# A change to a kernel

A Trainium2 kernel in Tile. Each change is traced through the code before it is run; then its result is given, and at the end why.

## The inputs

From the reference program:

~~~python
D_MODEL = 1024
BATCH = 1
SEQ = 1024
DEPTH = 2
GRID_W = 64
CTX_LEN = 256
HEAD_DIM = 64
SWA_HEADS = 6
SWA_KV_HEADS = 2
WINDOW = 128
GLB_HEADS = 6
GLB_KV_HEADS = 2
MLA_HEADS = 4
MLA_NOPE_DIM = 64
MLA_ROPE_DIM = 32
MLA_V_DIM = 64
MLA_Q_RANK = 256
MLA_KV_RANK = 128
MIX_WIDTH = (SWA_HEADS + GLB_HEADS) * HEAD_DIM + MLA_HEADS * MLA_V_DIM
BLOCK = 128
ROPE_THETA = 10000.0
N_EXPERTS = 16
N_GROUPS = 4
EXPERTS_PER_GROUP = N_EXPERTS // N_GROUPS
TOPK_GROUPS = 1
GROUP_SCORE_TOPK = 2
TOP_K = 2
D_EXPERT = 512
D_SHARED = 512
MOE_BLOCK = 128
EPS = 1e-6
NEG_INF = -1e30
IN_SPLIT_SIZES = (SWA_HEADS * HEAD_DIM, SWA_KV_HEADS * HEAD_DIM, SWA_KV_HEADS * HEAD_DIM,
                  GLB_HEADS * HEAD_DIM, GLB_KV_HEADS * HEAD_DIM, GLB_KV_HEADS * HEAD_DIM,
                  MLA_Q_RANK, MLA_KV_RANK, MLA_ROPE_DIM)
IN_WIDTH = sum(IN_SPLIT_SIZES)
IN_SPLIT_POINTS = tuple(int(p) for p in np.cumsum(IN_SPLIT_SIZES)[:-1])
_drawn_inputs = setup_inputs
def setup_inputs(seed: int = 0) -> dict:
    key = jax.random.key(seed)
    ks = jax.random.split(key, 26)
    L, D, E = DEPTH, D_MODEL, N_EXPERTS
    def nrm(k, shape, s):
        return jax.random.normal(k, shape, jnp.float32) * s
    return {
        "x": nrm(ks[0], (BATCH, SEQ, D), 1.0),
        "c": nrm(ks[1], (BATCH, D), 1.0),
        "ctx": nrm(ks[2], (BATCH, CTX_LEN, D), 1.0),
        "c_ctx": nrm(ks[3], (D,), 1.0),
        "w_mod": nrm(ks[4], (L, D, 6 * D), 0.5 * D ** -0.5),
        "b_mod": nrm(ks[5], (L, 6 * D), 0.02),
        "norm_mix_g": 1.0 + nrm(ks[6], (L, D), 0.1),
        "norm_ffn_g": 1.0 + nrm(ks[7], (L, D), 0.1),
        "w_in": nrm(ks[8], (L, D, IN_WIDTH), D ** -0.5),
        "w_out": nrm(ks[9], (L, MIX_WIDTH, D), MIX_WIDTH ** -0.5),
        "swa_sink": nrm(ks[10], (L, SWA_HEADS), 0.5),
        "glb_q_gain": 1.0 + nrm(ks[11], (L, HEAD_DIM), 0.1),
        "glb_k_gain": 1.0 + nrm(ks[12], (L, HEAD_DIM), 0.1),
        "mla_q_gain": 1.0 + nrm(ks[13], (L, MLA_Q_RANK), 0.1),
        "mla_w_uq": nrm(ks[14], (L, MLA_Q_RANK, MLA_HEADS * (MLA_NOPE_DIM + MLA_ROPE_DIM)), MLA_Q_RANK ** -0.5),
        "mla_kv_gain": 1.0 + nrm(ks[15], (L, MLA_KV_RANK), 0.1),
        "mla_w_ukv": nrm(ks[16], (L, MLA_KV_RANK, MLA_HEADS * (MLA_NOPE_DIM + MLA_V_DIM)), MLA_KV_RANK ** -0.5),
        "router_w": nrm(ks[17], (D, E), D ** -0.5),
        "router_bias": nrm(ks[18], (E,), 0.01),
        "exp_w_gate": nrm(ks[19], (L, E, D, D_EXPERT), D ** -0.5),
        "exp_w_up": nrm(ks[20], (L, E, D, D_EXPERT), D ** -0.5),
        "exp_w_down": nrm(ks[21], (L, E, D_EXPERT, D), D_EXPERT ** -0.5),
        "shr_w_gate": nrm(ks[22], (L, D, D_SHARED), D ** -0.5),
        "shr_w_up": nrm(ks[23], (L, D, D_SHARED), D ** -0.5),
        "shr_w_down": nrm(ks[24], (L, D_SHARED, D), D_SHARED ** -0.5),
        "final_norm_g": 1.0 + nrm(ks[25], (D,), 0.1),
    }
def setup_inputs(seed=0):
    import zlib
    import numpy as np
    out = dict(_drawn_inputs(seed))
    spreads = {}
    factors = {'swa_sink': 8.0, 'glb_q_gain': 5.028, 'glb_k_gain': 6.778, 'mla_q_gain': 4.125}
    for name, (base, spread) in spreads.items():
        noise = np.random.default_rng([zlib.crc32(name.encode()), seed]).standard_normal(out[name].shape)
        drawn = base * np.exp(spread * noise) if base else spread * noise
        out[name] = __import__('jax').numpy.asarray(drawn.astype(out[name].dtype))
    for name, factor in factors.items():
        out[name] = (out[name] * factor).astype(out[name].dtype)
    return out
~~~

## The kernel

This version passes the check below. Parts that the changes do not touch are left out, as marked.

~~~python
import heapq
from contextlib import ExitStack
import numpy as np
import concourse.bass as bass
import concourse.tile as tile
from concourse import mybir
F32 = mybir.dt.float32
F32R = mybir.dt.float32r
BF16 = mybir.dt.bfloat16
I32 = mybir.dt.int32
AF = mybir.ActivationFunctionType
OP = mybir.AluOpType
AX = mybir.AxisListType
ET = mybir.EngineType
PSUM = bass.MemoryType.PSUM
DRAM = bass.MemoryType.DRAM
P = 128
D = 1024
KD = D // P
DEPTH = 2
NB = 10
NCB = 2
# ... lines 23 to 30 stand in the diff
EPS = 1e-6
NEG = -1e30
MLA_SCALE = 96.0 ** -0.5
BUFS = dict(s=3, c=2, tp=3, P=10, pt=4, py=1, yt=1, sm=2, st=8, K=2, Q=2, V=2)
SPAN = (6.5, 12.8, 14.6)
PRI = {"step": 1.0, "max": 0.6, "exp": 3.0, "norm": 6.0, "lag": 3.0, "hi": 0.5, "lo": 1.0, "pv": 2.2, "low": 0.3, "out": 0.5}
HEADS = ([*range(16)], [*range(16)])
WO_LOAD = 100.0
WO_POOL = (2, 3)
WOUT = {"start": 25.0, "block": 11.6, "load": 14.0, "y": 8.0, "trans": 6.0}
# ... lines 41 to 47 stand in the diff
MW = 256
_CONST = (("ident", 128), ("rot", 1536), ("mask", 640),
          ("tok", NB), ("iota", E), ("key16", E), ("key4", 4), ("lev", 8), ("blk", OVF + 1), ("none", 256), ("tri", 128), ("sel", 2))
COFF, _o = {}, 0
for _n, _w in _CONST:
    COFF[_n] = (_o, _o + _w)
    _o += _w
CW = _o
def host_consts():
# ... lines 57 to 59 left out
    c["tri"] = (i[:, None] < i[None, :]) * 1.0
    sel = np.zeros((128, 2))
    for j in range(4):
        sel[32 * j, 0] = 1.0
        sel[32 * j + 1, 1] = 1.0
    c["sel"] = sel
# ... lines 66 to 69 left out
    c["tok"] = i[:, None] + 128.0 * np.arange(NB)[None, :]
# ... lines 71 to 75 left out
    c["none"] = np.tile(np.stack([T + i, 0 * i], 1).reshape(-1), (128, 1))
# ... lines 77 to 92 left out
class Plan:
    def __init__(self, room):
        self.room, self.ops, self.taken = dict(room), [], dict.fromkeys(room, 0)
    def add(self, eng, dur, run, at, after=(), take=(), give=()):
# ... lines 97 to 102 left out
    def order(self):
# ... lines 104 to 117 left out
        while len(order) < len(self.ops) or events:
            for eng, q in ready.items():
                wait = []
                while q and (eng is None or idle[eng] <= now):
# ... lines 122 to 131 left out
                    end = idle[eng] = now + o["dur"]
# ... lines 133 to 139 left out
            while events and events[0][0] <= now + 1e-9:
                _, _, what, i = heapq.heappop(events)
# ... lines 142 to 153 left out
    def run(self):
# ... lines 155 to 157 left out
class Net:
    def __init__(self, tc, I, out, dbg=None):
        self.tc, self.nc, self.I, self.out, self.dbg = tc, tc.nc, I, out, dbg or {}
        self.es = ExitStack()
    def pool(self, es, name, bufs=1, space=None, **kw):
# ... lines 163 to 166 left out
        return es.enter_context(self.tc.tile_pool(name=name, bufs=bufs, **kw))
    def t(self, pool, tag, shape, dt=F32, bufs=None):
        kw = {} if bufs is None else {"bufs": bufs}
        return pool.tile(list(shape), dt, name=tag, tag=tag, **kw)
    def split(self, hi, lo, src, eng=None):
        self.nc.scalar.copy(hi, src)
        (eng or self.nc.vector).tensor_tensor(lo, src, hi.bitcast(F32), op=OP.subtract)
    def mm3(self, ps, ah, al, bh, bl, start, stop):
        mm = self.nc.tensor.matmul
        mm(ps, ah, bh, start=start, stop=False)
        mm(ps, ah, bl, start=False, stop=False)
        mm(ps, al, bh, start=False, stop=stop)
# ... lines 179 to 185 left out
    def const(self, pool, first, last, q=None):
        a, b = COFF[first][0], COFF[last][1]
        t = self.t(pool, "c_" + first, [P, b - a])
        (q or self.nc.sync).dma_start(t[:], self.I["consts"][:, a:b])
        for n, (x, y) in COFF.items():
            if a <= x and y <= b:
                self.c[n] = t[:, x - a:y - a]
        return t
    def setup(self):
        nc, I = self.nc, self.I
        es = self.es
        self.cp = self.pool(es, "consts")
        self.dr = self.pool(es, "scratch", space=DRAM)
        self.rtp = self.pool(es, "rtp")
        self.sc = self.t(self.rtp, "sc", [P, NB, E])
        cp = self.cp
        self.c = {}
        self.const(cp, "ident", "ident")
        self.early = ExitStack()
        ep = self.pool(self.early, "early")
        tes = ExitStack()
        tp = self.pool(tes, "once")
        c2 = self.const(tp, "tri", "sel")
        self.ident = self.c["ident"]
        self.mhalf = self.t(cp, "mhalf", [P, 1])
        nc.vector.memset(self.mhalf[:], -0.5)
        self.sel = self.t(ep, "selr", [P, 2], F32R)
        nc.scalar.copy(self.sel[:], c2[:, 128:130])
        self.trib = self.t(cp, "trib", [P, P], BF16)
        nc.scalar.copy(self.trib[:], c2[:, 0:128])
        self.oneb = self.t(cp, "oneb", [P, P], BF16)
        nc.vector.memset(self.oneb[:], 1.0)
        self.scT = self.t(ep, "scT", [P, KD, 32])
        nc.vector.memset(self.scT[:], 0.0)
        craw = self.t(tp, "craw", [P, 2, KD])
        nc.scalar.dma_start(craw[:, 0], I["c"].rearrange("o (k p) -> p (o k)", p=P))
        nc.scalar.dma_start(craw[:, 1], I["c_ctx"].rearrange("(k p) -> p k", p=P))
        nc.scalar.activation(self.scT[:, :, 0], craw[:, 0], AF.Silu)
        nc.scalar.activation(self.scT[:, :, 1], craw[:, 1], AF.Silu)
        self.rw = self.t(cp, "rw", [P, KD, 32], F32R)
        rraw = self.t(tp, "rraw", [P, KD, E])
        nc.scalar.dma_start(rraw[:], I["router_w"].rearrange("(k p) e -> p k e", p=P))
        self.split(self.rw[:, :, 0:E], self.rw[:, :, E:2 * E], rraw[:])
        tes.close()
        self.rb = self.t(cp, "rb", [P, E])
        nc.scalar.dma_start(self.rb[:], I["router_bias"].partition_broadcast(P))
        self.mod = [[self.dr.tile([2, D], F32, name=f"mod{l}_{s}", tag=f"mod{l}_{s}") for s in range(6)]
# ... lines 233 to 236 left out
        for l in range(DEPTH):
            self.S.append(dict(
                q=d(f"q{l}", [2, 6, P, T]), k=d(f"k{l}", [2, 2, P, T]),
                v=d(f"v{l}", [8, P, NB, P]), mq=d(f"mq{l}", [2, 4, 96, T]), mk=d(f"mk{l}", [2, 4, 96, T]),
                x=[d(f"x{l}_{b}", [P, D], F32) for b in range(NB)],
                h2=self.h2, f=d(f"f{l}", [T + P, D]), tok=d(f"tok{l}", [NSLOT, 2], F32)))
    def mod_steps(self, pool, ps, l, c0, wtile, q):
        nc, I = self.nc, self.I
        W = MW
        st = {}
        def load(z):
            w = st[z] = wtile()
            nc.sync.dma_start(w[:], I["w_mod"][l, z * 512:(z + 1) * 512, c0:c0 + W].rearrange("(k p) n -> p k n", p=P))
        def first():
# ... lines 251 to 256 left out
        def second():
            m2, hl = ps("m2"), st["hl"]
            nc.tensor.matmul(m2[0:2, 0:W], self.sel[:], hl[:, 0], start=True, stop=False)
            nc.tensor.matmul(m2[0:2, 0:W], self.sel[:], hl[:, 1], start=False, stop=True)
            row = self.t(pool, "mrow", [2, 2, W], bufs=2)
            q.dma_start(row[:, 0], I["b_mod"][l, c0:c0 + W].partition_broadcast(2))
            seg, at = divmod(c0, D)
            if seg in (1, 4):
                g = I["norm_mix_g" if seg == 1 else "norm_ffn_g"][l, at:at + W]
                q.dma_start(row[:, 1], g.partition_broadcast(2))
            nc.vector.tensor_tensor(row[:, 0], m2[0:2, 0:W], row[:, 0], op=OP.add)
            if seg in (1, 4):
                nc.vector.scalar_tensor_tensor(row[:, 0], row[:, 0], 1.0, row[:, 1], op0=OP.add, op1=OP.mult)
            q.dma_start(self.mod[l][seg][:, at:at + W], row[:, 0])
        return load, first, second
    def first_mods(self, pool, hp, ps, st, w_load, w_split):
        nc, I = self.nc, self.I
        W, n = MW, D // MW
        A, B = st["A"], st["B"] = self.t(hp, "A", [P, D]), self.t(hp, "B", [P, D])
# ... lines 276 to 284 left out
        def load():
            if len(ld) == len(todo):
                w_load()
                return w_load()
            seg, at = todo[len(ld)]
            c0 = seg * D + at
            w = self.t(pool, "wmod", [P, KD, W], bufs=3)
            src = I["w_mod"][0, :, c0:c0 + W].rearrange("(k p) n -> p k n", p=P)
            nc.sync.dma_start(w[:, 0:4], src[:, 0:4])
            nc.sync.dma_start(w[:, 4:8], src[:, 4:8])
            ld.append(w)
        def first(i):
# ... lines 297 to 328 left out
    def mrow(self, pool, tag, l, seg, s, bufs=1):
# ... lines 330 to 343 left out
            tp = ps(self, "tp", [P, 4, P])
# ... lines 345 to 348 left out
    def gather(self, pool, l, b, bufs=1, q=None):
# ... lines 350 to 357 left out
    def prefetch(self, l):
        nc = self.nc
        pool = self.pool(self.pre_es, "pre", side="right")
        if l == DEPTH - 1:
            rows = {"fg": self.I["final_norm_g"]}
        else:
            rows = {"gate": self.mod[l][5][1, :], "A": self.mod[l + 1][1][1, :], "B": self.mod[l + 1][0][1, :]}
            t = self.pre[0] = self.t(pool, "x0", [P, D])
            nc.sync.dma_start(t[:], self.S[l]["x"][0])
        for n, r in rows.items():
            t = self.pre[n] = self.t(pool, n, [P, D])
            nc.sync.dma_start(t[:], r.partition_broadcast(P))
# ... lines 370 to 379 left out
        nc.vector.tensor_tensor(out, src, cb, op=OP.mult)
# ... lines 381 to 385 left out
    def projections(self, l, es):
        nc, I, tc = self.nc, self.I, self.tc
        S = self.S[l]
        pp = self.pool(es, "qkvp", space=PSUM)
        PSB = {"tp": 2, "qkv": 4, "aux": 2}
        ps = lambda s, tag, shape: s.t(pp, tag, shape, bufs=PSB[tag])
        wp = self.pool(es, "qkvw")
        rp = self.pool(es, "qkvr")
        hp = self.pool(es, "qkvh")
        psm = lambda tag: self.t(pp, {"m1": "tp", "m2": "aux"}[tag], [P, 512], bufs=2)
        st = {}
        wh, wl, raw, split = {}, {}, [], []
# ... lines 398 to 419 left out
        def w_split(n):
            while len(split) < min(n + 1, NW):
# ... lines 422 to 424 left out
                hi = self.t(wq if i else wp, f"wh{i}", [P, w], F32R)
                lo = slot((i - 1) % 9, F32R)
# ... lines 427 to 439 left out
        def fetch(b):
            lat = b >= NCB
            s = 0 if lat else 1
            if l and b == 0:
                st.update(self.pre)
            if b == NCB:
                if l:
                    st["gate"] = self.mrow(hp, "gate", l - 1, 5, s)
                st["A"] = self.mrow(hp, "A", l, 1, s)
                st["B"] = self.mrow(hp, "B", l, 0, s)
            if l == 0:
                x = self.t(hp, "x", [P, D], bufs=1)
                src = I["x"][0, (b - NCB) * P:(b - NCB + 1) * P] if lat else I["ctx"][0, b * P:(b + 1) * P]
                nc.scalar.dma_start(x[:], src)
                return x, st["A"], st["B"]
            return (*self.gather(hp, l - 1, b, q=nc.scalar if b == 1 else nc.sync), st["gate"], st["A"], st["B"])
        first = fetch(0)
# ... lines 457 to 466 left out
        def fronts(b, f):
            x, A, B = f[0], f[-2], f[-1]
# ... lines 469 to 472 left out
            def two():
                if l:
                    nc.vector.tensor_tensor(x[:], x[:], f[1][:], op=OP.add)
                    if b >= NCB:
                        nc.sync.dma_start(S["x"][b], x[:])
                d["h"] = f[1] if l else self.t(hp, "h", [P, D], bufs=1)
                d["r"] = self.norm_r(hp, x[:], d["h"])
            def three():
                self.norm_mod(x[:], d["r"], A[:], B[:], d["h"])
            hT = [None, None]
            def trans(g):
                t = hT[g] = self.t(hp, f"hT{g}", [P, 2, 4, P], F32R, bufs=1)
                tp = ps(self, "tp", [P, 4, P])
# ... lines 486 to 490 left out
        def product(b, g, hT, half, pt=None):
# ... lines 492 to 508 left out
        def ahead(n):
            while done["load"] < min(n, 2 * nmods):
                mods[done["load"] // 2][0](done["load"] % 2)
                done["load"] += 1
# ... lines 513 to 523 left out
        with tc.manual_schedule(engines={ET.PE, ET.Activation, ET.DVE, ET.Pool}):
            hT, fr = fronts(0, first)
# ... lines 526 to 530 left out
            for b in range(NB + 1):
# ... lines 532 to 534 left out
                for i in range(8):
                    g, half = divmod(i, 2)
# ... lines 537 to 556 left out
                if b + 1 < NB:
                    hT = hT2
# ... lines 559 to 562 left out
    def block_qkv(self, hp, ps, l, b, mla_w, gq, gm):
# ... lines 564 to 573 left out
        lo = 256 if kv_only else 0
# ... lines 575 to 708 left out
        nc, I = self.nc, self.I
# ... lines 710 to 729 left out
    def latent_plan(self, plan, ap, pp, l, yT, sk, at, y, wo_load, wo_split):
# ... lines 731 to 734 left out
        def load(h, at):
            new = h % 3 == 0 or h >= 12
            L[h] = {}
            kq = lambda: self.load_head(l, h, L, l and h == heads[0])
            v = lambda: self.load_values(ap, l, h, L)
            kq = plan.add("DMA", 2.0 if not new else 5.0 if h < 12 else 5.5, kq, at, loads[heads[heads.index(h) - 1]] if h != heads[0] else [],
                          [("Q", 1)] + ([("K", 1)] if new else []))
            v = plan.add("DMA", 1.8 if new else 0.0, v, at, [kq], [("V", 1)] if new else [])
            loads[h] = kq, v
            users[h] = {"K": [], "V": []}
# ... lines 745 to 787 left out
        for k in range(4):
            ld = plan.add("Activation", 0.1, lambda k=k: wo_load(k), at - WO_LOAD, [mid])
            ld = plan.add(None, 10.0, None, 0.0, [ld])
            for j in range(2):
                hi, lo = wo_split(k, j)
# ... lines 793 to 804 left out
    def ctx_plan(self, plan, ap, pp, l, yT, sk):
        at, ends, py, y = 0.0, [], {}, []
        L = {}
        for g in range(3):
            heads = range(6 * g, min(6 * g + 6, 16))
            def load(g=g):
                L[g] = self.load_ctx(ap, l, g)
# ... lines 812 to 835 left out
    def load_head(self, l, h, L, first=False):
# ... lines 837 to 841 left out
        K = L[h]["K"] = self.t(self.kq, "K", [P, 2, T], F32R, bufs=BUFS["K"]) if new else L[h - 1]["K"]
        Q = L[h]["Q"] = self.t(self.kq, "Q", [P, 2, T], F32R, bufs=BUFS["Q"])
# ... lines 844 to 858 left out
    def load_values(self, ap, l, h, L):
# ... lines 860 to 862 left out
        V = L[h]["V"] = self.t(ap, "V", [P, NB, P], F32R, bufs=BUFS["V"])
        self.nc.sync.dma_start(V[:].bitcast(F32), self.S[l]["v"][h // 3 if h < 12 else h - 8])
    def load_ctx(self, ap, l, g, q=None):
# ... lines 866 to 868 left out
        K = flat(self.t(self.kq, "K", [P, 2, T], F32R, bufs=2))
        Q = flat(self.t(self.kq, "Q", [P, 2, T], F32R, bufs=2))
        V = flat(self.t(ap, "V", [P, NB, P], F32R, bufs=2))
        t = slice(0, CTX)
        if g < 2:
            nk = 2
            K = K[:, 0:4 * CTX].rearrange("p (v z t) -> p v z t", v=2, z=2)
            Q = Q[:, 0:6 * CTX].rearrange("p (h t) -> p h t", t=CTX)
# ... lines 877 to 883 left out
        else:
            nk = 4
            K = K[:, 0:8 * CTX].rearrange("p (v z t) -> p v z t", v=4, z=2)
            Q = Q[:, 0:8 * CTX].rearrange("p (v z t) -> p v z t", v=4, z=2)
# ... lines 888 to 890 left out
        V = V[:, 0:nk * CTX].rearrange("p (v b d) -> p v b d", v=nk, b=NCB)
        dma(V.bitcast(F32), S["v"][2 * g:2 * g + nk, :, 0:NCB].rearrange("v p b d -> p v b d"))
        return K, Q, V
    def ctx_head(self, ap, pp, yT, h, L, g, sk, py):
# ... lines 895 to 898 left out
        def score():
            K, Q, _ = L[g]
# ... lines 901 to 935 left out
        def hi():
            d["pt"] = self.t(ap, "pt", [P, 2, 4, P], F32R, bufs=BUFS["pt"])
            nc.scalar.copy(d["pt"][:, 0], d["tp"][:])
        def lo():
# ... lines 940 to 960 left out
    def softmax(self, ap, pp, l, h, qb, L, Pd, sk):
# ... lines 962 to 974 left out
        def product(dst, a, b):
            K, Q = L[h]["K"], L[h]["Q"]
# ... lines 977 to 1044 left out
    def pv_plan(self, plan, ap, pp, yT, h, r, L, load, Pd, norms, at, span):
# ... lines 1046 to 1062 left out
        def hi(i):
# ... lines 1064 to 1066 left out
        def lo(i):
            n = tiles[i][2] - tiles[i][1]
            pt = st[i]
            nc.vector.tensor_tensor(pt[:, 1, 0:n], st["tp", i][:, 0:n], pt[:, 0, 0:n].bitcast(F32), op=OP.subtract)
# ... lines 1071 to 1074 left out
            nc.tensor.matmul(st["py"][:, (a - q0) * P:(b - q0) * P], L[h]["V"][:, kb], st[i][:, z, 0:b - a],
                             start=(i == z == 0), stop=stop)
# ... lines 1077 to 1085 left out
        ts, pv = [], []
# ... lines 1087 to 1101 left out
    def wout_load(self, l, pool, kq):
        raw = [self.t(pool, f"wo{i}", [P, D]) for i in range(KD)]
        w = []
        hi = {}
        def load(k):
            for i in (2 * k, 2 * k + 1):
                self.nc.scalar.dma_start(raw[i][:], self.I["w_out"][l, i * P:(i + 1) * P])
        def split(k, j):
            i = 2 * k + j
            def high():
                if not j:
                    hi[k] = self.t(kq, "KQ"[k % 2], [P, 2, T], F32R, bufs=2)
                h = hi[k][:, j, 0:D]
                w.append((h, self.t(pool, f"wo{(i - 1) % (KD + 1)}", [P, D], F32R)))
                self.nc.scalar.copy(h, raw[i][:])
            def low():
                h, lo = w[i]
                (self.nc.gpsimd if k in WO_POOL else self.nc.vector).tensor_tensor(
                    lo[:], raw[i][:], h.bitcast(F32), op=OP.subtract)
            return high, low
        return w, load, split
    def wout_plan(self, plan, ap, pp, l, yT, w, at, y, wo):
        nc, I, S = self.nc, self.I, self.S[l]
        mm = nc.tensor.matmul
        rows, row_ops = {}, {}
        def row(n, seg, s, at, tag, after=()):
            def load():
                if tag == "V":
                    t = self.t(ap, "V", [P, NB, P], F32R, bufs=BUFS["V"])[:].rearrange("p a b -> p (a b)").bitcast(F32)
                elif tag == "yt":
                    t = self.t(ap, "yt", [P, 2, 512], bufs=BUFS["yt"])[:].rearrange("p a b -> p (a b)")
                elif tag == "P":
                    t = self.t(ap, "P", [P, T], bufs=BUFS["P"])[:]
                else:
                    t = self.t(self.wop, tag, [P, D])[:]
                rows[n, s] = t[:, 0:D]
                nc.sync.dma_start(rows[n, s], self.mod[l][seg][s, :].partition_broadcast(P))
# ... lines 1139 to 1152 left out
    def wout_block(self, plan, ap, pp, l, yT, w, b, at, y, wo, rows, row_ops, late):
        nc, I, S = self.nc, self.I, self.S[l]
# ... lines 1155 to 1157 left out
        tp = lambda: self.t(ap, "P", [P, T], bufs=BUFS["P"])[:, 0:D]
        def load():
            d["x"] = tp()
            if l == 0:
                src = I["x"][0, (b - NCB) * P:(b - NCB + 1) * P] if b >= NCB else I["ctx"][0, b * P:(b + 1) * P]
            else:
                src = S["x"][b]
            nc.sync.dma_start(d["x"], src)
# ... lines 1166 to 1170 left out
        def product(n, kp):
# ... lines 1172 to 1174 left out
            for k in (2 * kp, 2 * kp + 1):
                hi, lo = (x[:, n * 512:(n + 1) * 512] for x in w[k])
# ... lines 1177 to 1201 left out
                nc.tensor.transpose(d["tp", g][:, j], d["h"][:, k * P:(k + 1) * P], self.ident)
        def hi(g):
            d["hT", g] = self.t(ap, "pt", [P, 2, 4, P], F32R, bufs=BUFS["pt"])
            nc.scalar.copy(d["hT", g][:, 0], d["tp", g][:])
        def lo(g):
            nc.vector.tensor_tensor(d["hT", g][:, 1], d["tp", g][:], d["hT", g][:, 0].bitcast(F32), op=OP.subtract)
# ... lines 1208 to 1229 left out
        for n in range(2):
# ... lines 1231 to 1234 left out
            adds.append(plan.add("Pool", 1.15, lambda n=n: add(n), at + 5.2 * (n + 1), [g, ld], [], [("sm", g)]))
# ... lines 1236 to 1240 left out
        def rest(nxt):
            t = at + 11.0
            sx = plan.add("Pool", 1.04, store, t + 2.5, adds)
            sq = plan.add("Activation", 1.05, square, t, adds, [("P", 1), ("st", 1)])
            r = plan.add("DVE", 0.07, mean, t, [sq])
            r = plan.add("Pool", 0.46, root, t, [r])
            nm = plan.add("DVE", 2.5, norm, t + 1.0, [r, row_ops["A", s], row_ops["B", s]], [], [("st", sq)])
            plan.add(None, 2.0, None, 0.0, [nm, sx], [], [("P", ld)])
            sh = plan.add("Pool", 1.04, store_h, t + 4.0, [nm])
            los, tr = [], []
            for g in range(2):
                tr.append(plan.add("PE", 0.44, lambda g=g: trans(g), t + WOUT["trans"] + g, [nm], [("tp", 1)]))
                x = plan.add("Activation", 0.48, lambda g=g: hi(g), t + WOUT["trans"] + g, tr[-1:], [("pt", 1)])
                los.append(plan.add("DVE", 0.6, lambda g=g: lo(g), t + WOUT["trans"] + g, [x], [], [("tp", 1)]))
            plan.add(None, 2.0, None, 0.0, tr + [sh], [], [("P", sq)])
            t += WOUT["trans"] + 4.0
            rt = plan.add("PE", 0.9, router, t, los, [("c", 1)], [("pt", 2)])
            c = plan.add("Activation", 0.16, logits1, t, [rt], [("sm", 1)])
            x = plan.add("PE", 0.06, logits2, t, [c], [], [("sm", c)])
# ... lines 1260 to 1266 stand in the diff
        b0 = NCB if l == DEPTH - 1 else 0
        nb = NB - b0
        self.const(rt, "tok", "none")
        c = self.c
        sc = self.sc[:, b0:NB]
        T3 = lambda tag, *s: self.t(rt, tag, [P, *s])
        tt, ts = V.tensor_tensor, V.tensor_scalar
        red = lambda o, i, op: V.tensor_reduce(o, i, axis=AX.X, op=op)
        row = lambda ap, n: ap.rearrange("p (o e) -> p o e", o=1).to_broadcast([P, nb, n])
        bi = T3("bi", nb, E)
        tt(bi[:], sc, row(self.rb[:], E), op=OP.add)
        pr = T3("pr", (OVF + 1) * E)[:, 0:nb * 24].rearrange("p (b j) -> p b j", j=6)
        b4 = bi[:].rearrange("p b (g i) -> p (b g) i", i=4)
        tt(pr[:, :, 0:3], b4[:, :, 0:3], b4[:, :, 1:4], op=OP.add)
# ... lines 1281 to 1299 left out
        ts(pen[:], g1[:], 1.0, 1e30, op0=OP.subtract, op1=OP.mult)
# ... lines 1301 to 1303 left out
        V.scalar_tensor_tensor(mb[:], oh[0][:], -3e30, mb[:], op0=OP.mult, op1=OP.add)
# ... lines 1305 to 1311 left out
        V.reciprocal(m[:], m[:])
        if l == DEPTH - 1:
            V.tensor_copy(self.toki[:], c["tok"])
        tw = T3("tw", nb, 2, 2)
        for j in range(2):
            V.tensor_copy(tw[:, :, j, 0], c["tok"][:, b0:NB])
            tt(tw[:, :, j, 1], w[j][:], m[:], op=OP.mult)
        A = self.t(rt, "A", [P, nb, E], BF16)
        tt(A[:], oh[0][:], oh[1][:], op=OP.add)
        yield
        p1 = ps(self, "tp", [P, nb, E])
        nc.tensor.matmul(p1[:], self.trib[:], A[:], start=True, stop=True)
        p2 = ps(self, "tp", [P, nb, E])
        nc.tensor.matmul(p2[:], self.oneb[:], A[:], start=True, stop=True)
        rk = T3("rk", nb, E)
        V.tensor_copy(rk[:], p1[:])
        cum = T3("cum", nb + 1, E)
        V.memset(cum[:, 0], 0.0)
        for b in range(nb):
            tt(cum[:, b + 1], p2[:, b], cum[:, b], op=OP.add)
        tt(rk[:], rk[:], cum[:, 0:nb], op=OP.add)
        cnt = cum[:, nb]
        ov = T3("ov", E)
        ts(ov[:], cnt, float(CAP), None, op0=OP.subtract)
        lv = T3("lv", E, 8)
        tt(lv[:], ov[:, :, None].to_broadcast([P, E, 8]),
           c["lev"].rearrange("p (o j) -> p o j", o=1).to_broadcast([P, E, 8]), op=OP.is_gt)
# ... lines 1339 to 1342 left out
        for i, s in enumerate((1, 2, 4, 8)):
            V.tensor_copy(nx[:, i, 0:s], cur[:, 0:s])
            tt(nx[:, i, s:], cur[:, s:], cur[:, 0:E - s], op=OP.add)
            cur = nx[:, i]
        end = cur
        base = T3("base", E)
        tt(base[:], end, nbk[:, 0], op=OP.subtract)
        nv = OVF + 1
        ob = T3("pr", nv * E)[:].rearrange("p (b e) -> p b e", e=E)
        tt(ob, end.rearrange("p (o e) -> p o e", o=1).to_broadcast([P, nv, E]),
           c["blk"][:, :, None].to_broadcast([P, nv, E]), op=OP.is_le)
# ... lines 1354 to 1366 stand in the diff
            for src, dst in ((rk[:], q[0]), (row(c["iota"], E), q[1]), (row(base[:], E), q[2])):
                tt(tmp[:], oh[j][:], src, op=OP.mult)
                red(dst[:], tmp[:], OP.add)
            ts(q[3][:], q[0][:], float(CAP), None, op0=OP.is_ge)
            ts(q[4][:], q[1][:], float(CAP), None, op0=OP.mult)
            tt(q[5][:], q[4][:], q[0][:], op=OP.add)
            ts(q[2][:], q[2][:], float(P), float(E * CAP - CAP), op0=OP.mult, op1=OP.add)
# ... lines 1374 to 1376 left out
        slot = self.t(rt, "slot", [P, nb, 2], I32)
        V.tensor_copy(slot[:], sf[:])
        nt = NSLOT // P
        rows = S["tok"][:, :].rearrange("(c p) o -> c (p o)", p=P)
        nc.sync.dma_start(rows, c["none"][0:nt])
        for b in range(nb):
            for j in range(2):
                G.indirect_dma_start(
                    out=S["tok"][:, :], out_offset=bass.IndirectOffsetOnAxis(ap=slot[:, b, j:j + 1], axis=0),
                    in_=tw[:, b, j], in_offset=None)
        yield
        zr = self.t(rt, "zr", [nt, P, 2])
        nc.sync.dma_start(zr[:].rearrange("c p o -> c (p o)"), rows)
# ... lines 1390 to 1399 stand in the diff
        return self.t(wp, f"c{n}", [P, 1024], dt)
    def load_half(self, w, kind, i, u, src):
        if kind == "gu":
            s = src[u][i * 256:(i + 1) * 256, :]
        else:
            s = src[2][u * 256:(u + 1) * 256, i * 512:(i + 1) * 512]
        self.nc.sync.dma_start(w[:].rearrange("p (k n) -> p k n", k=2), s.rearrange("(k p) n -> p k n", p=P))
    def gu_mm(self, g, hT, w, kps=range(4)):
        for kp in kps:
            for m in range(2):
                for k2 in range(2):
                    k = 2 * kp + k2
                    c = slice(k2 * 512, (k2 + 1) * 512)
                    hi, lo = w[kp][m]
                    self.mm3(g[m][:], hT[:, 0, k], hT[:, 1, k], hi[:, c], lo[:, c], k == 0, k == KD - 1)
    def d_mm(self, o, aT, w, ns=range(2)):
        for n in ns:
            for k in range(4):
                c = slice(k % 2 * 512, (k % 2 + 1) * 512)
                hi, lo = w[n][k // 2]
                self.mm3(o[n][:], aT[:, 0, k], aT[:, 1, k], hi[:, c], lo[:, c], k == 0, k == 3)
    def act(self, hp, g, a=None):
        a = a or self.t(hp, "a", [P, 512], bufs=2)
        self.nc.scalar.activation(a[:], g[0][:], AF.Silu)
        self.nc.vector.tensor_tensor(a[:], g[1][:], a[:], op=OP.mult)
        return a
    def actT(self, hp, ps, a, tp=None, aT=None):
        tp = tp or ps(self, "tp", [P, 4, P])
        for k in range(4):
            self.nc.tensor.transpose(tp[:, k], a[:, k * P:(k + 1) * P], self.ident)
        aT = aT or self.t(hp, "aT", [P, 2, 4, P], F32R, bufs=2)
        self.split(aT[:, 0], aT[:, 1], tp[:])
        return aT
    def y_out(self, hp, l, o, idx, w):
        self.add_rows(l, idx, self.y_of(hp, l, o, w))
    def y_of(self, hp, l, o, w, y=None):
        y = y or self.t(hp, "y", [P, D], bufs=2)
        a, b = (slice(n * 512, n * 512 + 512) for n in range(2))
        self.nc.scalar.mul(y[:, a], o[0][:], w)
        if l == DEPTH - 1:
            self.nc.gpsimd.tensor_tensor(y[:, a], y[:, a], self.gate[:, a], op=OP.mult)
            self.nc.vector.scalar_tensor_tensor(y[:, b], o[1][:], w, self.gate[:, b], op0=OP.mult, op1=OP.mult)
        else:
            self.nc.vector.tensor_scalar(y[:, b], o[1][:], w, None, op0=OP.mult)
        return y
    def add_rows(self, l, idx, y):
        self.nc.gpsimd.indirect_dma_start(
            out=self.S[l]["f"][:, :], out_offset=bass.IndirectOffsetOnAxis(ap=idx, axis=0),
            in_=y[:], in_offset=None, compute_op=OP.add)
    def moe(self, l):
        nc, I, tc = self.nc, self.I, self.tc
        S = self.S[l]
# ... lines 1452 to 1454 left out
        with es:
            pp = self.pool(es, "moep", space=PSUM)
            wp = self.pool(es, "moew")
# ... lines 1458 to 1460 left out
            two = lambda: (ps(self, "g", [P, 512]), ps(self, "u", [P, 512]))
            outp = lambda: (ps(self, "o", [P, 512]), ps(self, "o", [P, 512]))
            def fetch(src=None, idx=None, hr=None):
                hr = hr or self.t(hp, "hr", [P, D], bufs=2)
                if idx is None:
                    nc.sync.dma_start(hr[:], src)
                else:
# ... lines 1468 to 1475 stand in the diff
                        k = 4 * g + j
                        nc.tensor.transpose(tp[:, j], hr[:, k * P:(k + 1) * P], self.ident)
                    self.split(hT[:, 0, 4 * g:4 * g + 4], hT[:, 1, 4 * g:4 * g + 4], tp[:])
                return hT, half
            def both(hr):
                hT, half = hidden(hr)
                half(0)
                half(1)
                return hT
# ... lines 1485 to 1492 left out
            W = {}
            todo = [(*x, u) for x in order for u in range(2)]
            free = [*range(10, 20), *range(10), *range(20, CELLS)]
            raws, held = [], {}
            e_pool = lambda x: x[1] >= 0 and x[0::2] + x[3:] in BY_POOL
            def top_up():
                while todo and len(raws) < RAWS and len(free) > 2:
                    kind, e, i, u = x = todo.pop(0)
# ... lines 1501 to 1503 left out
            def piece(n=1):
                for _ in range(n):
                    if raws and len(free) > 1:
                        x, c, r = raws.pop(0)
                        held[x] = [free.pop(0), free.pop(0)]
                        hi, lo = W[x] = [self.cell(wp, m) for m in held[x]]
                        self.split(hi[:], lo[:], r[:], nc.gpsimd if e_pool(x) else None)
                        free.append(c)
                    top_up()
            def release(kind, e, n):
                for i in range(n):
                    for u in range(2):
                        free.extend(held[kind, e, i, u])
                top_up()
            gus = lambda e: [[W["gu", e, i, u] for u in range(2)] for i in range(4)]
            ds_ = lambda e: [[W["d", e, i, u] for u in range(2)] for i in range(2)]
            rt_es = ExitStack()
            rt = self.pool(rt_es, "route")
            sh = {}
            def sh_out(b, o, n):
# ... lines 1524 to 1527 left out
                if last:
                    nc.vector.tensor_tensor(y[:, c], o[n][:], self.gate[:, c], op=OP.mult)
                    if n:
                        self.add_rows(l, self.toki[:, b:b + 1], y)
                elif n == 0:
                    nc.scalar.copy(y[:, c], o[n][:])
                else:
# ... lines 1535 to 1541 stand in the diff
                    self.toki = self.t(hp, "toki", [P, NB], I32)
                hr = {b0: fetch(S["h2"][b0 * P:(b0 + 1) * P, :])}
                top_up()
                piece(4)
                hT = {b0: both(hr[b0])}
                piece(4)
                a = {}
                for b in blocks + [NB]:
                    if b < NB:
                        if b + 1 < NB:
                            hr[b + 1] = fetch(S["h2"][(b + 1) * P:(b + 2) * P, :])
                        g = two()
                        self.gu_mm(g, hT[b], gus(-1), range(0, 2))
                    if b == b0:
                        piece(4)
                    if b > b0:
                        aT = self.actT(hp, ps, a[b - 1])
                    if b < NB:
                        self.gu_mm(g, hT[b], gus(-1), range(2, 4))
                        a[b] = self.act(hp, g)
                        if b > b0 and b < b0 + 4:
                            piece(2)
                        if b == NB - 1:
                            release("gu", -1, 4)
                            piece(4)
                    if b + 1 < NB:
                        hT[b + 1], half = hidden(hr[b + 1])
                        half(0)
                    if b > b0:
                        o = outp()
                        self.d_mm(o, aT, ds_(-1), [0])
                        sh_out(b - 1, o, 0)
                    if b + 1 < NB:
                        half(1)
                    if b > b0:
                        self.d_mm(o, aT, ds_(-1), [1])
                        sh_out(b - 1, o, 1)
                    if b == NB:
                        release("d", -1, 2)
# ... lines 1581 to 1629 stand in the diff
                self.gu_mm(g, hT[e, 0], w, [0])
                piece(2)
                self.gu_mm(g, hT[e, 0], w, [1])
            if e:
                aT = self.actT(hp, ps, a[e - 1, 0])
            piece(2)
            if e < E:
                self.gu_mm(g, hT[e, 0], w, [2])
# ... lines 1638 to 1655 stand in the diff
            if e:
                d = ds_(e - 1)
                o = outp()
                self.d_mm(o, aT, d, [0])
            if more:
                half(1)
# ... lines 1662 to 1714 stand in the diff
        with es:
            fp = self.pool(es, "fin")
            fg = self.pre["fg"]
            for b in range(NCB, NB):
                x = self.t(fp, "x", [P, D], bufs=8)
                nc.sync.dma_start(x[:], self.S[-1]["f"][b * P:(b + 1) * P, :])
                o = self.t(fp, "o", [P, D], bufs=2)
# ... lines 1722 to 1726 left out
    def run(self, upto=99):
# ... lines 1728 to 1759 left out
def kernel(**inputs):
# ... lines 1761 to 1763 left out
    arrays, I = {}, {}
    for name in _INS + ["consts"]:
        a = host_consts() if name == "consts" else np.ascontiguousarray(inputs[name])
        arrays[f"in_{name}_dram"] = a
        I[name] = nc.dram_tensor(f"in_{name}_dram", a.shape, mybir.dt.from_np(a.dtype), kind="ExternalInput").ap()
# ... lines 1769 to 1773 left out
~~~

## The check

Each version is built for the chip and then run in the instruction-level simulator with its race detector on. The run must end, and the outputs must be finite and agree with the reference within bounds. A version can fail by a data race, a semaphore race, a deadlock, NaN or inf, wrong values, a read of memory that it has not written, or a refusal by the build. The simulator fills memory that was never written with NaN and refuses most reads of bytes that still belong to an earlier tile. Tile gives a tile its slot at its first write; tiles of one tag take their slots in the order in which the code first writes them, while other ready work may be reordered; a deadlock over slots is found when the kernel is built.

## Change 1, to the kernel above

~~~diff
--- before.py
+++ after.py
@@ -23,8 +23,9 @@
 T = NB * P
 CTX = NCB * P
 E = 16
-CAP = 256
-OVF = 18
+CAP = 384
+OVF = 14
+EB = CAP // P
 NSLOT = E * CAP + OVF * P
 IN_W = 1696
 GRP = ((0, 448), (448, 896), (896, 1280), (1280, 1696))
@@ -41,7 +42,7 @@
 LAG = {"PE": 0.25, "Activation": 0.15, "DVE": 0.2, "Pool": 0.15, "DMA": 2.0}
 SAME = {"Activation": 0.13, "DVE": 0.13, "Pool": 0.13}
 NW = 9
-CELLS = 36
+CELLS = 35
 RAWS = 8
 BY_POOL = (("d", 1, 1),)
 OV = [(*x, u) for x in [("gu", i) for i in range(4)] + [("d", i) for i in range(2)] for u in range(2)]
@@ -1260,7 +1261,7 @@
             x = plan.add("Activation", 0.08, logits3, t, [x], [("st", 1)])
             plan.add("DVE", 0.1, logits4, t, [x], [], [("c", 1), ("st", x)])
         return rest
-    def route(self, l, rt, ps):
+    def route(self, l, rt, hp, ps):
         nc = self.nc
         S = self.S[l]
         V, G = nc.vector, nc.gpsimd
@@ -1354,13 +1355,14 @@
         oe = T3("oe", nv)
         red(oe[:], ob, OP.add)
         ts(oe[:], oe[:], float(E - 1), None, op0=OP.min)
-        self.oei = self.t(self.rtp, "oei", [P, nv], I32)
+        self.oei = self.t(hp, "oei", [P, nv], I32)
         V.tensor_copy(self.oei[:], oe[:])
+        self.flag = self.t(hp, "flag", [P, EB * E], I32)
         fl = T3("fl", E)
-        ts(fl[:], cnt, float(P), None, op0=OP.is_gt)
-        self.flag = self.t(self.rtp, "flag", [P, E + 1], I32)
-        V.tensor_copy(self.flag[:, 0:E], fl[:])
-        V.tensor_copy(self.flag[:, E:E + 1], end[:, E - 1:E])
+        for j in range(1, EB):
+            ts(fl[:], cnt, float(j * P), None, op0=OP.is_gt)
+            V.tensor_copy(self.flag[:, j * E:(j + 1) * E], fl[:])
+        V.tensor_copy(self.flag[:, 0:1], end[:, E - 1:E])
         q = [T3(f"q{j}", nb) for j in range(6)]
         sf = T3("sf", nb, 2)
         for j in range(2):
@@ -1390,10 +1392,10 @@
         pt = ps(self, "tp", [P, 4, P])
         for j in range(2):
             nc.tensor.transpose(pt[:, j, 0:nt], zr[:, :, j], self.ident[0:nt, 0:nt])
-        self.gidx = self.t(self.rtp, "gidx", [P, nt + 1], I32)
+        self.gidx = self.t(hp, "gidx", [P, nt + 1], I32)
         V.memset(self.gidx[:, nt:], 0)
         V.tensor_copy(self.gidx[:, 0:nt], pt[:, 0, 0:nt])
-        self.gw = self.t(self.rtp, "gw", [P, nt])
+        self.gw = self.t(hp, "gw", [P, nt])
         V.tensor_copy(self.gw[:], pt[:, 1, 0:nt])
         yield
     def cell(self, wp, n, dt=F32R):
@@ -1468,8 +1470,8 @@
                     nc.gpsimd.indirect_dma_start(out=hr[:], out_offset=None, in_=S["h2"][:, :],
                                                  in_offset=bass.IndirectOffsetOnAxis(ap=idx, axis=0))
                 return hr
-            def hidden(hr):
-                hT = self.t(hp, "hT", [P, 2, KD, P], F32R, bufs=2)
+            def hidden(hr, hT=None):
+                hT = hT or self.t(hp, "hT", [P, 2, KD, P], F32R, bufs=2)
                 def half(g):
                     tp = ps(self, "tp", [P, 4, P])
                     for j in range(4):
@@ -1535,7 +1537,7 @@
                     nc.vector.tensor_copy(y[:, c], o[n][:])
                     nc.sync.dma_start(S["f"][b * P:(b + 1) * P, :], y[:])
             with tc.manual_schedule(engines={ET.PE, ET.Activation, ET.DVE, ET.Pool}):
-                routing = self.route(l, rt, ps)
+                routing = self.route(l, rt, hp, ps)
                 blocks = list(range(b0, NB))
                 if last:
                     self.gate = self.mrow(hp, "gate", l, 5, 0)
@@ -1581,49 +1583,46 @@
                     if b in (b0, b0 + 1, NB - 2):
                         next(routing)
                     if b == NB - 1:
-                        hr = fetch(idx=self.gidx[:, 0:1])
+                        hr = fetch(idx=self.rows(0, 0)[0])
                 rt_es.close()
-                def ahead():
-                    cells = [free.pop(0) for _ in OV]
-                    raw = [self.cell(wp, c, F32) for c in cells]
-                    load = self.ov_load(l, raw, 0)
-                    for k in range(len(OV)):
-                        load(k)
-                    hr = fetch(idx=self.gidx[:, 2 * E:2 * E + 1])
-                    self.prefetch(l)
-                    return raw, [c for c in range(CELLS) if c not in cells], hr
-                first = self.routed(l, hp, ps, two, outp, fetch, hidden, both, hr, piece, release, ahead, gus, ds_)
-            nov = nc.values_load(self.flag[0:1, E:E + 1], min_val=0, max_val=OVF,
+                self.routed(l, hp, ps, two, outp, fetch, hidden, both, hr, piece, release, gus, ds_)
+            nov = nc.values_load(self.flag[0:1, 0:1], min_val=0, max_val=OVF,
                                  skip_runtime_bounds_check_because="bounded by the number of assignments")
             with tc.For_i(0, nov, 1) as i:
-                self.overflow(l, hp, wp, i, *first, fetch, both, two, outp, ps)
-    def routed(self, l, hp, ps, two, outp, fetch, hidden, both, hr, piece, release, ahead, gus, ds_):
+                self.overflow(l, hp, wp, i, fetch, both, two, outp, ps)
+    def routed(self, l, hp, ps, two, outp, fetch, hidden, both, hr, piece, release, gus, ds_):
         nc, tc = self.nc, self.tc
         engines = (ET.PE, ET.Activation, ET.DVE, ET.Pool)
         flags = {}
-        def load_flag(e):
-            flags[e] = nc.values_load(self.flag[0:1, e:e + 1], engines=list(engines), min_val=0, max_val=1,
-                                      skip_runtime_bounds_check_because="a comparison's result")
-        def second(e, run, *engines):
-            for arm in tc.Switch({x: flags[e] for x in engines}, 2):
+        def load_flags(e):
+            for j in range(1, EB):
+                flags[e, j] = nc.values_load(self.flag[0:1, j * E + e:j * E + e + 1], engines=list(engines), min_val=0, max_val=1,
+                                             skip_runtime_bounds_check_because="a comparison's result")
+        def having(e, j, run, *engines):
+            for arm in tc.Switch({x: flags[e, j] for x in engines}, 2):
                 if arm:
                     run()
-        def rows2(e):
+        def gather2(e):
             t = self.t(hp, "hr", [P, D], bufs=2)
-            second(e, lambda: fetch(idx=self.gidx[:, 2 * e + 1:2 * e + 2], hr=t), ET.Pool)
+            having(e, 1, lambda: fetch(idx=self.rows(e, 1)[0], hr=t), ET.Pool)
             return t
-        load_flag(0)
+        def hidden2(e, hr):
+            t = hidden(hr)
+            having(e, 1, lambda: (t[1](0), t[1](1)), *three)
+            having(e, 2, lambda: fetch(idx=self.rows(e, 2)[0], hr=hr), ET.Pool)
+            return t
+        three = engines[0:3]
+        load_flags(0)
         hT = {(0, 0): both(hr)}
-        hT[0, 1], half = hidden(rows2(0))
-        second(0, lambda: (half(0), half(1)), ET.PE, ET.Activation, ET.DVE)
+        hr2 = gather2(0)
+        hT[0, 1], half = hidden2(0, hr2)
         piece(8)
         a = {}
         for e in range(E + 1):
             more = e + 1 < E
             if more:
-                load_flag(e + 1)
-                hr = fetch(idx=self.gidx[:, 2 * e + 2:2 * e + 3])
-                hr2 = rows2(e + 1)
+                load_flags(e + 1)
+                hr = fetch(idx=self.rows(e + 1, 0)[0])
             if e < E:
                 w = gus(e)
                 g = two()
@@ -1638,18 +1637,25 @@
             if e:
                 tp = ps(self, "tp", [P, 4, P])
                 aT2 = self.t(hp, "aT", [P, 2, 4, P], F32R, bufs=2)
-                second(e - 1, lambda: self.actT(hp, ps, a[e - 1, 1], tp, aT2), ET.PE, ET.Activation, ET.DVE)
+                having(e - 1, 1, lambda: self.actT(hp, ps, a[e - 1, 1], tp, aT2), *three)
             piece(2)
             if e < E:
                 self.gu_mm(g, hT[e, 0], w, [3])
                 a[e, 0] = self.act(hp, g)
                 g = two()
                 a[e, 1] = self.t(hp, "a", [P, 512], bufs=2)
-                second(e, lambda: (self.gu_mm(g, hT[e, 1], w), self.act(hp, g, a[e, 1])), ET.PE, ET.Activation, ET.DVE)
+                having(e, 1, lambda: (self.gu_mm(g, hT[e, 1], w), self.act(hp, g, a[e, 1])), *three)
+                a[e, 2] = self.t(hp, "a2", [P, 512])
+                def third():
+                    h, half = hidden(hr2, hT[e, 1])
+                    half(0)
+                    half(1)
+                    self.gu_mm(g, h, w)
+                    self.act(hp, g, a[e, 2])
+                having(e, 2, third, *three)
                 release("gu", e, 4)
-            if e == E - 1:
-                first = ahead()
             if more:
+                hr2 = gather2(e + 1)
                 hT[e + 1, 0], half = hidden(hr)
                 half(0)
             piece(1)
@@ -1662,53 +1668,55 @@
             piece(1)
             if e:
                 self.d_mm(o, aT, d, [1])
-                self.y_out(hp, l, o, *self.rows(2 * e - 2))
+                self.y_out(hp, l, o, *self.rows(e - 1, 0))
                 piece(1)
             if more:
-                hT[e + 1, 1], half = hidden(hr2)
-                second(e + 1, lambda: (half(0), half(1)), ET.PE, ET.Activation, ET.DVE)
+                hT[e + 1, 1], half = hidden2(e + 1, hr2)
             piece(1)
             if e:
                 o = outp()
                 y = self.t(hp, "y", [P, D], bufs=2)
-                idx, gw = self.rows(2 * e - 1)
-                second(e - 1, lambda: (self.d_mm(o, aT2, d), self.y_of(hp, l, o, gw, y), self.add_rows(l, idx, y)), *engines)
+                def down(j):
+                    idx, gw = self.rows(e - 1, j)
+                    self.d_mm(o, aT2, d)
+                    self.add_rows(l, idx, self.y_of(hp, l, o, gw, y))
+                having(e - 1, 1, lambda: down(1), *engines)
+                tp = ps(self, "tp", [P, 4, P])
+                having(e - 1, 2, lambda: (self.actT(hp, ps, a[e - 1, 2], tp, aT2), down(2)), *engines)
                 release("d", e - 1, 2)
+            if e == E - 1:
+                self.prefetch(l)
             piece(4)
-        return first
-    def rows(self, i):
+    def rows(self, e, j):
+        i = EB * e + j
         return self.gidx[:, i:i + 1], self.gw[:, i:i + 1]
-    def ov_load(self, l, raw, i):
+    def overflow(self, l, hp, wp, i, fetch, both, two, outp, ps):
         nc, I = self.nc, self.I
         ds = bass.ds
         e = nc.values_load(self.oei[0:1, ds(i, 1)], engines=[ET.SP], min_val=0, max_val=E - 1,
                            skip_runtime_bounds_check_because="clamped")
         src = tuple(I[n][l, ds(e, 1)].rearrange("o k n -> (o k) n") for n in ("exp_w_gate", "exp_w_up", "exp_w_down"))
-        return lambda k: self.load_half(raw[k], *OV[k], src)
-    def overflow(self, l, hp, wp, i, raw, cells, hr, fetch, both, two, outp, ps):
-        nc = self.nc
-        ds = bass.ds
-        hT = both(hr)
-        gw = self.t(hp, "ovw", [P, 1], bufs=1)
-        nc.vector.tensor_copy(gw[:], self.gw[:, ds(i + 2 * E, 1)])
-        ge = self.t(hp, "ovg", [P, 2], I32, bufs=1)
-        nc.vector.tensor_copy(ge[:], self.gidx[:, ds(i + 2 * E, 2)])
-        fetch(idx=ge[:, 1:2], hr=hr)
-        load = self.ov_load(l, raw, i + 1)
-        g = two()
+        gw = self.t(hp, "ovw", [P, 1])
+        nc.vector.tensor_copy(gw[:], self.gw[:, ds(i + EB * E, 1)])
+        ge = self.t(hp, "ovg", [P, 1], I32)
+        nc.vector.tensor_copy(ge[:], self.gidx[:, ds(i + EB * E, 1)])
+        hT = both(fetch(idx=ge[:]))
         w = {}
         for n, x in enumerate(OV):
-            w[x] = hi, lo = [self.cell(wp, c) for c in cells[2 * n:2 * n + 2]]
-            self.split(hi[:], lo[:], raw[n][:])
-            load(n)
+            c = [2 * n, 2 * n + 1, 2 * len(OV) + n % 4]
+            raw = self.cell(wp, c[2], F32)
+            self.load_half(raw, *x, src)
+            w[x] = hi, lo = [self.cell(wp, m) for m in c[0:2]]
+            self.split(hi[:], lo[:], raw[:])
         half = lambda kind, j: {j: [w[kind, j, u] for u in range(2)]}
+        g = two()
         for j in range(4):
             self.gu_mm(g, hT, half("gu", j), [j])
         aT = self.actT(hp, ps, self.act(hp, g))
         o = outp()
         for j in range(2):
             self.d_mm(o, aT, half("d", j), [j])
-        self.y_out(hp, l, o, ge[:, 0:1], gw[:])
+        self.y_out(hp, l, o, ge[:], gw[:])
     def final(self):
         nc, I = self.nc, self.I
         es = ExitStack()
~~~

### Trace

1. The hunks, in order.
- Constants: CAP 256→384, OVF 18→14, EB = 3, NSLOT = 16·384 + 14·128 = 7936, nt = 62.
- CELLS 36→35: tags c0..c34 of `wp`.
- `route` takes `hp`; `oei`, `flag`, `gidx`, `gw` move from `rtp` to `hp`; `flag` becomes [P,48], with the block count in column 0.
- `hidden` accepts an existing hT.
- `moe`: `ahead` is removed; `nov` reads `flag[0:1, 0:1]`.
- `routed`: two flags per expert, `having`, `gather2`, `hidden2`; a third block `third` writes a new tile "a2" and reuses `g`, `hT[e, 1]`, `hr2`; `down(j)` reuses `o`, `y`, `aT2`; one more "tp" per trip outside `third`; `prefetch` moves.
- `rows(e, j)` indexes 3e+j.
- `overflow` loads its own weights into cells 24..27 and splits into cells 0..23.

2. Constants. Layer 0 has 1280·2 = 2560 assignments. Do 14 overflow blocks suffice? With k experts above 384, the blocks number at most k + (2560 − 385k)/128, and one expert holds at most 1280 tokens. k=1: ceil(896/128) = 7. k=2: 7+7 = 14. k=3: excess 1408, under 11+3. The bound is 14 = OVF. `lev` has 8 levels, and 7 are needed. `rows` is [62, 256] and `c["none"][0:62]` has 62 of 128 partitions. `pt[:, j, 0:62]` lies within 128 columns. The largest routed index is 3·15+2 = 47. Overflow reads i+48 ≤ 61 < 62, and `oei` index ≤ 13 < 15. All are in range.

3. `flag`. The loop writes columns 16..31 (cnt > 128) and 32..47 (cnt > 256); column 0 gets `end`. Columns 1..15 are never written. `load_flags` reads j·16+e for j = 1, 2, that is 16..47, and `nov` reads column 0, so no reader touches 1..15. `fl` is rewritten on DVE between tracked tile accesses. Since cnt > 256 implies cnt > 128, arm j=2 runs only where arm j=1 ran.

4. Moved pool. The four tiles are written in `route` before `self.rows(0, 0)` is first called at b = NB−1; the third `next(routing)` comes at b = NB−2. They are last read in `overflow`, which still receives `hp`. The line creating `hp` is left out. `final` reads `self.pre["fg"]` and `f`, and none of these four tiles, so no printed reader outlives the pool.

5. Tag "hr", two slots. `routed` enters with hr(0,0), read by `both(hr)`. `gather2(0)` takes the other slot as hr2(0). At e=0, `fetch` for hr(1,0) takes the slot of hr(0,0), whose readers are done. hr2(0) is read by `hidden2(0)`, refilled with block 2 by Pool, and read by `third`. The moved line `hr2 = gather2(e + 1)` stands after `having(e, 2, third, *three)`, so hr2(1) waits on readers that come earlier in every engine's order. At e=14 the same pattern gives hr(15,0) and hr2(15). At e=15 `more` is false, so `hr2` is still expert 15's tile when `third` runs; at e=7 it is expert 7's, set on trip 6. Never more than two tiles are live.

6. Refill of `hr`. Can the block-2 gather overwrite rows that block-1 transposes still read? In `hidden2`, `having(e, 1, lambda: (t[1](0), t[1](1)), *three)` precedes `having(e, 2, lambda: fetch(..., hr=hr), ET.Pool)`, on the same tile object. The write follows the PE reads as a write-after-read on one tile, and `third`'s transposes follow it as a read-after-write. The order comes from the tile's tracked accesses, not from queue position; the Trainium skill, "DMA: Bandwidth & Descriptors", says that only the completion semaphore shows the data has landed. How these waits are met when an arm is skipped is not printed, and the Trainium skill does not say.

7. Tag "hT", two slots. `third` calls `hidden(hr2, hT[e, 1])`, so no slot is taken. Its splits overwrite hT[e,1] after the 24·2 matmuls of arm j=1 that read it. hT[e+1,0] takes the slot of hT[e,0], last read by `gu_mm(..., [3])`; hT[e+1,1] takes that of hT[e,1], last read in `third`. Inside `third` the name `half` is local, so the outer `half(1)` still belongs to hT[e+1,0].

8. PSUM reuse of `g` and `o`. `gu_mm` starts each bank with `k == 0`, and `d_mm` likewise for each n. The Trainium skill, "PSUM — Partial Sum Buffer", states that the first matmul of a group clears the bank's written-bits and overwrites. Each tile is [P,512] fp32, one bank, with one group open at a time. The second group's matmuls follow the ACT and DVE reads in `act` and `y_of` through the same tile objects. No accumulation onto block 1 remains.

9. Tiles created inside an arm. `third` calls `half`, which runs `tp = ps(self, "tp", [P, 4, P])` inside the arm, twice. No "tp" tile is live across it: the `tp` for `aT2` was written and read in an earlier arm, and the next one belongs to the outer `half(0)`. Whatever the slot count, the earlier holders' readers precede in order. The definition of `ps` is left out.

10. Tag "a2", one slot. a[e,2] is written in `third` on trip e. a[e−1,2] is read by `actT` in the last arm of trip e: `having(e - 1, 2, lambda: (self.actT(hp, ps, a[e - 1, 2], tp, aT2), down(2)), *engines)`. On trip 0, a[0,2] takes the slot. On trip 1, `a[e, 2] = self.t(hp, "a2", [P, 512])` passes no `bufs`, and `third` writes a[1,2] in the middle of the trip. The read of a[0,2] comes at the end of trip 1, after that write in code order. Two tiles of the tag are live together. By contrast "a" has `bufs=2`: a[e−1,0] is read before a[e,0] is written, and a[e−1,1] before a[e,1].

11. How many slots does "a2" have? It takes the pool's count. `pool` defaults to `bufs=1`, the line creating `hp` is left out, and double-buffered tiles in `hp` each state `bufs=2` ("hr", "hT", "a", "aT", "y"). With one slot, ACT's Silu into a[1,2] needs the release of a[0,2], which needs PE's transposes of a[0,2] in the last arm of trip 1. Under `manual_schedule` for PE, Activation, DVE and Pool, that arm stands after `third`. Its PE work stands behind `third`'s and behind the outer `half(0)`, whose split on ACT stands behind the stuck Silu; its `tp` and `aT2` splits need ACT too. The slot cannot be freed before the write that needs it. This is a cycle over slots, independent of the flag values, and the build meets it on trip 1.

12. Remaining places. `down(2)` rewrites `y` after the scatter of `down(1)` reads it, and both accumulate into `f` as accesses of one DRAM tile; padding rows use T+i with weight 0. `free` with 35 cells is 10..19, 0..9, 20..34; 8 raws leave 27 for hi/lo pairs, one fewer than before, and the ordering list is left out. `overflow` uses cells 0..23 and 24 + n%4 ≤ 27 < 35; a raw cell is reused after its split. `self.rows` for e=16 gives indices 45..47. Space: "a2" adds 2 KiB and a cell of 4 KiB goes.

13. Weighing. Indices, flags, "hr", "hT" and PSUM groups close. The lifetime overlap of a[e−1,2] and a[e,2] is certain from the printed order, and with the printed default of one slot it blocks at build time, ahead of any run-time fault such as a race across arms in step 6. The forecast is a deadlock over the "a2" slot.

Verdict before the run: it deadlocks (chance of passing: 14 in 100).

### Result

The version deadlocked.

~~~text
DeadlockException: Deadlock detected!
Tile c12_13044 (needed by I-13045, InstDMACopy from kernel.py::1408) is waiting for a slot of tag 'c12' (without tag= or offset=, a tile's tag is its name) of pool 'moew' (bufs=1); all of that tag's slots are held by c12_12527.
Tile c11_13063 (needed by I-13064, InstDMACopy from kernel.py::1408) is waiting for a slot of tag 'c11' (without tag= or offset=, a tile's tag is its name) of pool 'moew' (bufs=1); all of that tag's slots are held by c11_12534.
Tile c15_13090 (needed by I-13091, InstDMACopy from kernel.py::1408) is waiting for a slot of tag 'c15' (without tag= or offset=, a tile's tag is its name) of pool 'moew' (bufs=1); all of that tag's slots are held by c15_12545.
Tile c2_13114 (needed by I-13115, InstDMACopy from kernel.py::1408) is waiting for a slot of tag 'c2' (without tag= or offset=, a tile's tag is its name) of pool 'moew' (bufs=1); all of that tag's slots are held by c2_12552.
Tile hr_13046 (needed by I-13047, BassTileSwitchBlock from kernel.py::1602) is waiting for a slot of tag 'hr' (without tag= or offset=, a tile's tag is its name) of pool 'moeh' (bufs=2); all of that tag's slots are held by hr_12752, hr_12844.
Tile c6_13140 (needed by I-13141, InstDMACopy from kernel.py::1408) is waiting for a slot of tag 'c6' (without tag= or offset=, a tile's tag is its name) of pool 'moew' (bufs=1); all of that tag's slots are held by c6_12765.
Tile c1_13216 (needed by I-13217, InstDMACopy from kernel.py::1408) is waiting for a slot of tag 'c1' (without tag= or offset=, a tile's tag is its name) of pool 'moew' (bufs=1); all of that tag's slots are held by c1_12779.
Tile c20_13222 (needed by I-13223, InstDMACopy from kernel.py::1408) is waiting for a slot of tag 'c20' (without tag= or offset=, a tile's tag is its name) of pool 'moew' (bufs=1); all of that tag's slots are held by c20_12808.
[cut]
~~~

## Trying a fix

Steps 10 and 11 found it. The printed part, cut before any "a2" line, fits trip 1: `third` stalls, so c12_12527 (likely a `gu` weight of expert 1), hr_12752 and hr_12844 stay held, and hr_13046 waits. "a2" needs two slots.

~~~diff
--- before.py
+++ after.py
@@ -1646,5 +1646,5 @@
                 a[e, 1] = self.t(hp, "a", [P, 512], bufs=2)
                 having(e, 1, lambda: (self.gu_mm(g, hT[e, 1], w), self.act(hp, g, a[e, 1])), *three)
-                a[e, 2] = self.t(hp, "a2", [P, 512])
+                a[e, 2] = self.t(hp, "a2", [P, 512], bufs=2)
                 def third():
                     h, half = hidden(hr2, hT[e, 1])
~~~

With two slots a[e,2] is written while a[e-1,2] waits for its transposes, and a[e-2,2] was read a trip earlier. The patch adds 2 KiB per partition: both "a2" slots together take the 4 KiB of the dropped cell, while the larger `flag`, `gidx` and `gw` need some hundred bytes more. Space is therefore tight, and the left-out pools decide it. A fault across the switch arms may also have been hidden. Passing is still likelier. Chance of passing: 77 in 100.

The patched version passed the check.

The run bears out the cause: adding the second "a2" slot alone ends the deadlock, and the space suffices. It cures the fault without adding order; it gives up 2 KiB per partition. That c12_12527 is a `gu` weight of expert 1 remains a guess at left-out ordering lines. The pass covers these inputs and the simulator; the patched version was not run on a chip.

## Why change 1 failed

The deciding rule is Tile's: a tile takes its slot at its first write, and the slot comes back only after its last access, here its last reader. Before the change no "a2" tile existed. The tag "a" was protected by its `bufs=2` and by the code order: each older tile was read by `actT` before the tile two allocations later was written.

On a chip. The build stops while the instructions are being ordered, so no program exists and nothing reaches a chip.

The trace in hindsight. Steps 10 and 11 decided the case. The slot count rested on the left-out line creating `hp`; the deadlock and the pass with `bufs=2` bear it out. Step 4 is wrong in one detail: of the four tiles, `flag` is last read in `moe`, by the line that loads `nov`, and not in `overflow`. Steps 6, 9 and 12 also leaned on what is not printed (the waits at a skipped arm, `ps`, the cell order with 35 cells); the patch leaves all of this unchanged, and the patched version passed in the simulator on these inputs.

To carry over. When a software-pipelined loop gains a new tile that is written on trip e and read on trip e+1, check whether the next write of that tag comes before that read in code order. If it does, and the read cannot run ahead of that write, one slot deadlocks: the tag needs a slot for each tile live at once, or the read must be moved ahead of the write. The `bufs` that the tag actually gets must be read from the call or the pool's setting.
